# Interleaving the first expert's token transposes with its gate/up matmuls on the tensor engine

A Trainium2 kernel in raw Bass, reviewed for correctness before it was run.

## The reference

~~~python
import math
import jax, jax.numpy as jnp
from jax import lax
import numpy as np
D_MODEL = 2048
BATCH = 1
SEQ = 128
DEPTH = 1
DEC_BATCH = 1
DEC_SEQ = 512
PAST_LEN = 128
GRID_W = 64
N_HEADS = 12
HEAD_DIM = 128
D_ATTN = N_HEADS * HEAD_DIM
D_SSM = 512
SSM_GROUP = 16
N_GROUPS = D_SSM // SSM_GROUP
STATE_DIM = 64
D_MIX = D_ATTN + D_SSM
D_IN = 3 * D_ATTN + D_SSM
WIN_H = 8
WIN_W = 16
Q_COL_BLOCK = 16
K_COL_BLOCK = 32
N_COL_BLOCKS = GRID_W // Q_COL_BLOCK
CTX_Q_BLOCK = 128
N_EXPERTS = 16
EXPERT_FF = 1024
CAPACITY_FACTOR = 2
EPS = 1e-6
NEG_INF = -1e30
kernel_name = "hymba_natten_s5_ec_diffusion_step"
def rmsnorm(x, g):
    xf = x.astype(jnp.float32)
    y = xf * lax.rsqrt(jnp.mean(xf * xf, axis=-1, keepdims=True) + EPS)
    return (y * g.astype(jnp.float32)).astype(x.dtype)
def adaln(cond, w_ada, b_ada):
    m = jax.nn.silu(cond) @ w_ada + b_ada
    return jnp.split(m[:, None, :], 6, axis=-1)
def modulate(x, shift, scale):
    return x * (1 + scale) + shift
def mixer_inputs(h, p):
    B, L, _ = h.shape
    z = h @ p['w_in']
    q = rmsnorm(z[..., :D_ATTN].reshape(B, L, N_HEADS, HEAD_DIM), p['q_norm'])
    k = rmsnorm(z[..., D_ATTN:2 * D_ATTN].reshape(B, L, N_HEADS, HEAD_DIM), p['k_norm'])
    v = z[..., 2 * D_ATTN:3 * D_ATTN].reshape(B, L, N_HEADS, HEAD_DIM)
    u = z[..., 3 * D_ATTN:]
    return q, k, v, u
def context_attention(q, k, v):
    B, L, H, dh = q.shape
    nb = L // CTX_Q_BLOCK
    qb = jnp.moveaxis(q.reshape(B, nb, CTX_Q_BLOCK, H, dh), 1, 0)
    scale = HEAD_DIM ** -0.5
    def block(qi):
        s = jnp.einsum('bqhd,bkhd->bhqk', qi, k).astype(jnp.float32) * scale
        pr = jax.nn.softmax(s, axis=-1).astype(v.dtype)
        return jnp.einsum('bhqk,bkhd->bqhd', pr, v)
    o = lax.map(block, qb)
    return jnp.moveaxis(o, 0, 1).reshape(B, L, H * dh)
def _col_tables():
    j = np.arange(N_COL_BLOCKS)
    k_start = np.clip(j * Q_COL_BLOCK - WIN_W // 2, 0, GRID_W - K_COL_BLOCK)
    key_cols = k_start[:, None] + np.arange(K_COL_BLOCK)[None, :]
    q_cols = j[:, None] * Q_COL_BLOCK + np.arange(Q_COL_BLOCK)[None, :]
    cs = np.clip(q_cols - WIN_W // 2, 0, GRID_W - WIN_W)
    kc = key_cols[:, None, :]
    mask = (kc >= cs[..., None]) & (kc < cs[..., None] + WIN_W)
    dc_idx = np.clip(kc - q_cols[..., None], -(WIN_W - 1), WIN_W - 1) + (WIN_W - 1)
    return key_cols, mask, dc_idx
def neighbourhood_attention(q, k, v, k_ctx, v_ctx, rpb):
    B, L, H, dh = q.shape
    rows = L // GRID_W
    kh = min(WIN_H, rows)
    key_cols, col_mask, dc_idx = _col_tables()
    qg = q.reshape(B, rows, N_COL_BLOCKS, Q_COL_BLOCK, H, dh)
    kg = k.reshape(B, rows, GRID_W, H, dh)
    vg = v.reshape(B, rows, GRID_W, H, dh)
    rpb_cols = rpb[:, :, dc_idx]
    mask = jnp.asarray(col_mask)[:, :, None, :]
    scale = HEAD_DIM ** -0.5
    n_loc = kh * K_COL_BLOCK
    def row_block(r):
        rs = jnp.clip(r - kh // 2, 0, rows - kh)
        kr = lax.dynamic_slice_in_dim(kg, rs, kh, axis=1)[:, :, key_cols]
        vr = lax.dynamic_slice_in_dim(vg, rs, kh, axis=1)[:, :, key_cols]
        qr = lax.dynamic_index_in_dim(qg, r, axis=1, keepdims=False)
        s_loc = jnp.einsum('bjqhd,bijkhd->bhjqik', qr, kr).astype(jnp.float32) * scale
        dr_idx = rs + jnp.arange(kh) - r + (WIN_H - 1)
        bias = jnp.transpose(rpb_cols[:, dr_idx], (0, 2, 3, 1, 4))
        s_loc = jnp.where(mask, s_loc + bias.astype(jnp.float32), NEG_INF)
        s_loc = s_loc.reshape(B, H, N_COL_BLOCKS, Q_COL_BLOCK, n_loc)
        s_ctx = jnp.einsum('bjqhd,bkhd->bhjqk', qr, k_ctx).astype(jnp.float32) * scale
        pr = jax.nn.softmax(jnp.concatenate([s_loc, s_ctx], axis=-1), axis=-1).astype(v.dtype)
        p_loc = pr[..., :n_loc].reshape(B, H, N_COL_BLOCKS, Q_COL_BLOCK, kh, K_COL_BLOCK)
        o = (jnp.einsum('bhjqik,bijkhd->bjqhd', p_loc, vr)
             + jnp.einsum('bhjqk,bkhd->bjqhd', pr[..., n_loc:], v_ctx))
        return o.reshape(B, GRID_W, H * dh)
    o = lax.map(row_block, jnp.arange(rows))
    return jnp.moveaxis(o, 0, 1).reshape(B, L, H * dh)
def ssm_discretize(p):
    a = lax.complex(p['ssm_a_re'].astype(jnp.float32), p['ssm_a_im'].astype(jnp.float32))
    dt = jnp.exp(p['ssm_log_dt'].astype(jnp.float32))[..., None]
    a_bar = jnp.exp(a * dt)
    b = lax.complex(p['ssm_b_re'].astype(jnp.float32), p['ssm_b_im'].astype(jnp.float32))
    b_bar = ((a_bar - 1) / a)[..., None] * b
    return a_bar, b_bar
def _ssm_combine(e1, e2):
    a1, b1 = e1
    a2, b2 = e2
    return a1 * a2, a2 * b1 + b2
def ssm_scan(uc, a_bar, b_bar, reverse):
    bu = jnp.einsum('blgc,gpc->blgp', uc, b_bar)
    a = jnp.broadcast_to(a_bar[None, None], (1, uc.shape[1]) + a_bar.shape)
    return lax.associative_scan(_ssm_combine, (a, bu), axis=1, reverse=reverse)
def s5_states(u, p, h0):
    B, L, _ = u.shape
    a_bar, b_bar = ssm_discretize(p)
    uc = u.astype(jnp.float32).reshape(B, L, N_GROUPS, SSM_GROUP).astype(jnp.complex64)
    hs = []
    for direction in range(2):
        a_cum, h = ssm_scan(uc, a_bar[direction], b_bar[direction], reverse=(direction == 1))
        if h0 is not None:
            h = h + a_cum * h0[:, direction][:, None]
        hs.append(h)
    return hs
def s5_readout(hs, u, p):
    B, L, _ = u.shape
    c = lax.complex(p['ssm_c_re'].astype(jnp.float32), p['ssm_c_im'].astype(jnp.float32))
    uf = u.astype(jnp.float32)
    y = p['ssm_d'].astype(jnp.float32) * uf
    for direction in range(2):
        y = y + jnp.einsum('blgp,gcp->blgc', hs[direction], c[direction]).real.reshape(B, L, D_SSM)
    g = jax.nn.gelu(y)
    out = g * jax.nn.sigmoid(g @ p['w_glu'].astype(jnp.float32) + p['b_glu'].astype(jnp.float32))
    return out.astype(u.dtype)
def expert_choice_ffn(x, p):
    B, L, D = x.shape
    cap = CAPACITY_FACTOR * L // N_EXPERTS
    aff = jax.nn.softmax((x @ p['w_router']).astype(jnp.float32), axis=-1)
    g, idx = lax.top_k(jnp.swapaxes(aff, 1, 2), cap)
    bidx = jnp.arange(B)[:, None, None]
    xs = x[bidx, idx]
    h = (jax.nn.silu(jnp.einsum('becd,edf->becf', xs, p['w_gate']))
         * jnp.einsum('becd,edf->becf', xs, p['w_up']))
    y = jnp.einsum('becf,efd->becd', h, p['w_down']) * g[..., None].astype(x.dtype)
    return jnp.zeros_like(x).at[bidx, idx].add(y)
def context_layer(x, mod, p):
    sh1, sc1, g1, sh2, sc2, g2 = mod
    h = modulate(rmsnorm(x, p['norm1']), sh1, sc1)
    q, k, v, u = mixer_inputs(h, p)
    attn = context_attention(q, k, v)
    hs = s5_states(u, p, None)
    finals = jnp.stack([hs[0][:, -1], hs[1][:, 0]], axis=1)
    ssm = s5_readout(hs, u, p)
    x = x + g1 * (jnp.concatenate([attn, ssm], axis=-1) @ p['w_out'])
    h = modulate(rmsnorm(x, p['norm2']), sh2, sc2)
    x = x + g2 * expert_choice_ffn(h, p)
    return x, k, v, finals
def latent_layer(x, mod, k_ctx, v_ctx, h0, p):
    sh1, sc1, g1, sh2, sc2, g2 = mod
    h = modulate(rmsnorm(x, p['norm1']), sh1, sc1)
    q, k, v, u = mixer_inputs(h, p)
    attn = neighbourhood_attention(q, k, v, k_ctx, v_ctx, p['rpb'])
    ssm = s5_readout(s5_states(u, p, h0), u, p)
    x = x + g1 * (jnp.concatenate([attn, ssm], axis=-1) @ p['w_out'])
    h = modulate(rmsnorm(x, p['norm2']), sh2, sc2)
    x = x + g2 * expert_choice_ffn(h, p)
    return x
def setup_inputs(seed: int = 0) -> dict:
    key = jax.random.key(seed)
    ks = jax.random.split(key, 32)
    f32 = jnp.float32
    def nrm(k, shape, s):
        return jax.random.normal(k, shape, f32) * s
    G, P = N_GROUPS, STATE_DIM
    n = jnp.arange(P, dtype=f32)
    return {
        "x_prompt": nrm(ks[0], (BATCH, SEQ, D_MODEL), 1.0),
        "x_sample": nrm(ks[1], (DEC_BATCH, DEC_SEQ, D_MODEL), 1.0),
        "cache_k": nrm(ks[2], (DEC_BATCH, DEPTH, PAST_LEN, N_HEADS, HEAD_DIM), 1.0),
        "cache_v": nrm(ks[3], (DEC_BATCH, DEPTH, PAST_LEN, N_HEADS, HEAD_DIM), 1.0),
        "state_ssm_re": nrm(ks[4], (DEC_BATCH, DEPTH, 2, G, P), 0.5),
        "state_ssm_im": nrm(ks[5], (DEC_BATCH, DEPTH, 2, G, P), 0.5),
        "c": nrm(ks[6], (DEC_BATCH, D_MODEL), 1.0),
        "c_ctx": nrm(ks[7], (D_MODEL,), 1.0),
        "w_ada": nrm(ks[8], (DEPTH, D_MODEL, 6 * D_MODEL), 0.5 * D_MODEL ** -0.5),
        "b_ada": nrm(ks[9], (DEPTH, 6 * D_MODEL), 0.02),
        "norm1_g": 1.0 + nrm(ks[10], (DEPTH, D_MODEL), 0.02),
        "norm2_g": 1.0 + nrm(ks[11], (DEPTH, D_MODEL), 0.02),
        "w_in": nrm(ks[12], (DEPTH, D_MODEL, D_IN), D_MODEL ** -0.5),
        "q_norm_g": 1.0 + nrm(ks[13], (DEPTH, HEAD_DIM), 0.02),
        "k_norm_g": 1.0 + nrm(ks[14], (DEPTH, HEAD_DIM), 0.02),
        "rel_pos_bias": nrm(ks[15], (DEPTH, N_HEADS, 2 * WIN_H - 1, 2 * WIN_W - 1), 0.5),
        "ssm_a_re": -0.5 + nrm(ks[16], (DEPTH, 2, G, P), 0.01),
        "ssm_a_im": math.pi * n + nrm(ks[17], (DEPTH, 2, G, P), 0.01),
        "ssm_log_dt": jax.random.uniform(ks[18], (DEPTH, 2, G), f32, math.log(0.001), math.log(0.1)),
        "ssm_b_re": nrm(ks[19], (DEPTH, 2, G, P, SSM_GROUP), SSM_GROUP ** -0.5),
        "ssm_b_im": nrm(ks[20], (DEPTH, 2, G, P, SSM_GROUP), SSM_GROUP ** -0.5),
        "ssm_c_re": nrm(ks[21], (DEPTH, 2, G, SSM_GROUP, P), P ** -0.5),
        "ssm_c_im": nrm(ks[22], (DEPTH, 2, G, SSM_GROUP, P), P ** -0.5),
        "ssm_d": nrm(ks[23], (DEPTH, D_SSM), 0.5),
        "w_glu": nrm(ks[24], (DEPTH, D_SSM, D_SSM), D_SSM ** -0.5),
        "b_glu": nrm(ks[25], (DEPTH, D_SSM), 0.02),
        "w_out": nrm(ks[26], (DEPTH, D_MIX, D_MODEL), D_MIX ** -0.5),
        "w_router": nrm(ks[27], (DEPTH, D_MODEL, N_EXPERTS), D_MODEL ** -0.5),
        "w_expert_gate": nrm(ks[28], (DEPTH, N_EXPERTS, D_MODEL, EXPERT_FF), D_MODEL ** -0.5),
        "w_expert_up": nrm(ks[29], (DEPTH, N_EXPERTS, D_MODEL, EXPERT_FF), D_MODEL ** -0.5),
        "w_expert_down": nrm(ks[30], (DEPTH, N_EXPERTS, EXPERT_FF, D_MODEL), EXPERT_FF ** -0.5),
    }
def reference(x_prompt, x_sample, cache_k, cache_v, state_ssm_re, state_ssm_im, c, c_ctx,
              w_ada, b_ada, norm1_g, norm2_g, w_in, q_norm_g, k_norm_g, rel_pos_bias,
              ssm_a_re, ssm_a_im, ssm_log_dt, ssm_b_re, ssm_b_im, ssm_c_re, ssm_c_im,
              ssm_d, w_glu, b_glu, w_out, w_router, w_expert_gate, w_expert_up, w_expert_down):
    xp = x_prompt
    xs = x_sample
    ks_out, vs_out, hre_out, him_out = [], [], [], []
    for l in range(DEPTH):
        p = dict(norm1=norm1_g[l], norm2=norm2_g[l], w_in=w_in[l], q_norm=q_norm_g[l],
                 k_norm=k_norm_g[l], rpb=rel_pos_bias[l], ssm_a_re=ssm_a_re[l],
                 ssm_a_im=ssm_a_im[l], ssm_log_dt=ssm_log_dt[l], ssm_b_re=ssm_b_re[l],
                 ssm_b_im=ssm_b_im[l], ssm_c_re=ssm_c_re[l], ssm_c_im=ssm_c_im[l],
                 ssm_d=ssm_d[l], w_glu=w_glu[l], b_glu=b_glu[l], w_out=w_out[l],
                 w_router=w_router[l], w_gate=w_expert_gate[l], w_up=w_expert_up[l],
                 w_down=w_expert_down[l])
        mod_ctx = adaln(c_ctx[None, :], w_ada[l], b_ada[l])
        mod_lat = adaln(c, w_ada[l], b_ada[l])
        xp, k_l, v_l, h_l = context_layer(xp, mod_ctx, p)
        ks_out.append(k_l)
        vs_out.append(v_l)
        hre_out.append(jnp.real(h_l))
        him_out.append(jnp.imag(h_l))
        h0 = lax.complex(state_ssm_re[:, l].astype(jnp.float32), state_ssm_im[:, l].astype(jnp.float32))
        xs = latent_layer(xs, mod_lat, cache_k[:, l], cache_v[:, l], h0, p)
    new_cache_k = jnp.stack(ks_out, axis=1)
    new_cache_v = jnp.stack(vs_out, axis=1)
    new_state_re = jnp.stack(hre_out, axis=1)
    new_state_im = jnp.stack(him_out, axis=1)
    return (xp, xs, new_cache_k, new_cache_v, new_state_re, new_state_im)
_drawn_inputs = setup_inputs
def setup_inputs(seed=0):
    import zlib
    import numpy as np
    out = dict(_drawn_inputs(seed))
    spreads = {}
    factors = {'cache_k': 3.801,
     'cache_v': 3.13,
     'state_ssm_re': 3.573,
     'state_ssm_im': 3.532,
     'norm1_g': 2.946,
     'norm2_g': 7.852,
     'q_norm_g': 8.0,
     'k_norm_g': 2.847,
     'rel_pos_bias': 5.431,
     'ssm_a_re': 19.059,
     'ssm_c_re': 3.299,
     'ssm_c_im': 3.23,
     'w_glu': 6.728,
     'b_glu': 52.402}
    for name, (base, spread) in spreads.items():
        noise = np.random.default_rng([zlib.crc32(name.encode()), seed]).standard_normal(out[name].shape)
        drawn = base * np.exp(spread * noise) if base else spread * noise
        out[name] = __import__('jax').numpy.asarray(drawn.astype(out[name].dtype))
    for name, factor in factors.items():
        out[name] = (out[name] * factor).astype(out[name].dtype)
    return out
~~~

## The kernel before

This version passed the check below.

Parts that the change does not touch are left out, as marked.

~~~python
from contextlib import ExitStack, contextmanager
import math
import numpy as np
import concourse.bass as bass
from concourse import mybir
F32 = mybir.dt.float32
U32 = mybir.dt.uint32
ALU = mybir.AluOpType
ACT = mybir.ActivationFunctionType
AX = mybir.AxisListType.X
P = 128
D = 2048
KT = D // P
N_CTX = 128
N_LAT = 512
TOK = N_CTX + N_LAT
TT = TOK // P
GRID_W = 64
ROWS = N_LAT // GRID_W
HEADS = 12
HD = 128
D_ATTN = HEADS * HD
D_SSM = 512
STATE = 64
SSM_C = 16
MIX_T = (D_ATTN + D_SSM) // P
EXPERTS = 16
FF = 1024
CAP_L = 2 * N_LAT // EXPERTS
CAP_C = 2 * N_CTX // EXPERTS
SLOTS = CAP_L + CAP_C
EPS = 1e-6
NEG = -1e30
RPB_W = 31
RPB_H = 15
SPAN = 7 * RPB_W + 32 + 16
RPB_PAD = 16
BANK = 512
ADA_RING = 4
ADA_PIECES = 16
KEY_START = [0, 64, 192, 256]
VARIANT = [0, 1, 1, 2]
SSM_FIRST, SSM_EACH = 4, 6
BIAS_OFF = [16, 8, 0]
START = 12
RING_SLOTS = 8
LATE_PAIRS = 8
LATE_STEP = 24
NEAR = 4
# ... lines 50 to 68 left out
def trunk_step(nc, t, out):
    ctx = ExitStack()
    with ctx:
        def sb(name, shape, dt=F32):
            return ctx.enter_context(nc.sbuf_tensor(name, shape, dt))
        free = []
        def sem(name):
            return ctx.enter_context(nc.semaphore(name))
# ... lines 77 to 82 left out
        mod_d = nc.dram_tensor("mod_rows", (2, 6 * D), F32, kind="Internal").ap()
        u_d = nc.dram_tensor("u_rows", (TOK, D_SSM), F32, kind="Internal").ap()
        k_d = nc.dram_tensor("k_lags", (4, SSM_C, 8, 240), F32, kind="Internal").ap()
        h2_d = nc.dram_tensor("h2_rows", (TOK, D), F32, kind="Internal").ap()
        PS = ctx.enter_context(nc.psum_tensor("PS", [P, 8 * BANK], F32))
# ... lines 88 to 121 left out
        X_ = take(64 * SSM_C + 16)
        X = X_[:, 0:1024].rearrange("p (g c) -> p g c", c=SSM_C)
# ... lines 124 to 136 left out
        Q = take(22 * P, 64).rearrange("p (n h s) -> p n h s", n=22, h=2)
# ... lines 138 to 146 left out
        BT = take(2048).rearrange("p (e n) -> p e n", e=16)
        W = take(16 * 144).rearrange("p (d i j c) -> p d i j c", d=2, i=8, j=9)
        cs = take(2560).rearrange("p (x e n) -> p x e n", x=2, e=16)
        magT = take(1280).rearrange("p (e n) -> p e n", e=16)
        T = take(1024).rearrange("p (i n) -> p i n", i=8)
# ... lines 152 to 160 left out
        NW = 5
# ... lines 162 to 252 left out
        BLOCKS = [(0, 0), (0, 1), (0, 2), (0, 3), (1, 0), (1, 1), (1, 2), (1, 3), (2, 0), (2, 1), (2, 2), (2, 3),
# ... lines 254 to 263 left out
        RING = RING_SLOTS
# ... lines 265 to 374 left out
        s_ss2 = free_sem("s_ss2")
        s_xsevd = sem("s_xsevd")
        s_x1out = sem("s_x1out")
        s_h2out = [sem(f"s_h2out{i}") for i in range(2)]
# ... lines 379 to 393 left out
        s_xsT = sem("s_xsT")
        s_xsev = sem("s_xsev")
        s_used = free_sem("s_used")
        s_sg = sem("s_sg")
# ... lines 398 to 418 left out
        ORDER = [0, 1, 8, 2, 3, 9, 4, 5, 10, 6, 7, 11]
        USED = [0, 1, 3, 2, 4, 6, 5, 7, 9, 8, 10, 11]
# ... lines 421 to 445 left out
        def _(sp):
# ... lines 447 to 459 left out
            def chunk_used(n):
                if n < 8:
                    sp.wait_ge(*((s_wfree, n + 1) if n < 7 else (s_v, TT)))
                elif n < 32:
                    job, part = n // 4 - 2, n % 4
                    sp.wait_ge(*((s_wfree, 7 + 3 * job + part + 1) if part < 3 else (s_v, TT * (job + 2))))
# ... lines 466 to 468 left out
            def ring(n):
                if n >= NW:
                    chunk_used(n - NW)
                if n < 8:
                    src, k = w_in_v[:, 2 * n:2 * n + 2, 3 * D_ATTN:3 * D_ATTN + D_SSM], 2
                elif n < 32:
                    job, part = n // 4 - 2, n % 4
                    col = 2 * D_ATTN + 256 * job
# ... lines 477 to 633 left out
        def _(act):
# ... lines 635 to 786 left out
            for g in range(6 * TT):
# ... lines 788 to 793 left out
                if 0 <= m < 4:
                    if at_ == 0:
                        a_out(m)
                    elif at_ == 2:
                        k_out(m)
                    elif at_ == 3:
                        toeplitz_in(m)
                    elif at_ == 4:
                        y_out_(m)
                    elif at_ == 5:
                        g_out(m)
                        if m < 3:
# ... lines 806 to 862 left out
            def late(h, first, n):
                for m in range(LATE_STEP * h + first, min(LATE_STEP * h + first + n, 16 * 16)):
# ... lines 865 to 868 left out
                    if k == 0:
                        if p >= 3:
                            act.wait_ge(s_late_mm, (p - 3) // 2 + 1)
                    elif i >= 3:
                        act.wait_ge(s_padd, i - 2)
                    act.activation(prod[i % 3] if k else acc_ctx[p % 3], late_ring[k // 8][:, k % 8, :], ACT.Identity,
# ... lines 875 to 1017 left out
            def tokens_out(e, s, blocks):
                for b in blocks:
                    act.wait_ge(s_xsT, 4 * e + b + 1)
                    rows = bank(6 + b % 2).rearrange("p (k r) -> p k r", k=4)
                    for k in range(4 * b, 4 * b + 4):
                        act.activation(xsT[s][:, k, 0:CAP_L], rows[:, k % 4, 0:P:2], ACT.Identity,
                                       scale=scale_ch[:, 0, k:k + 1], bias=shift_ch[:, 0, k:k + 1])
                        last = act.activation(xsT[s][:, k, CAP_L:SLOTS], rows[:, k % 4, 1:P:8], ACT.Identity,
                                              scale=scale_ch[:, 1, k:k + 1], bias=shift_ch[:, 1, k:k + 1])
                    last.then_inc(s_xsev, 1)
            def hidden(e):
                act.wait_ge(s_used, START + done_gate_up(e))
# ... lines 1030 to 1046 left out
        def _(pe):
# ... lines 1048 to 1053 left out
            def turn_x(i):
                pe.wait_ge(s_xn, i + 1)
                for b in range(4):
                    if i == 4:
                        pe.wait_ge(s_xev, b + 1)
                    elif i:
                        pe.wait_ge(s_xevd, 4 * (i - 1) + b + 1)
                    for k in range(4):
# ... lines 1062 to 1075 left out
            def columns(g, part):
# ... lines 1077 to 1082 left out
                if g == 2:
                    pe.wait_ge(s_tab, 2 + 2 * part)
                elif g == 3 and part == 0:
                    pe.wait_ge(s_tab, 10)
                for b in range(4):
# ... lines 1088 to 1098 left out
            def u_block(k, tiles):
                if k % 2 == 0 and 0 in tiles:
                    landed_chunk(k // 2)
                for tt in tiles:
# ... lines 1103 to 1106 left out
                    if k == KT - 1:
                        last.then_inc(s_v, 1)
                    elif k % 2 and tt == TT - 1:
                        last.then_inc(s_wfree, 1)
            turn_x(0)
# ... lines 1112 to 1192 left out
            def k_(m):
                pe.wait_ge(s_W, m + 1)
                pe.wait_ge(s_z, m + 1)
                for i2 in range(2):
                    for part in range(4):
                        for q in range(4):
# ... lines 1199 to 1203 left out
                            if part == 0:
                                lhs, rhs, at_ = b1, W[:, 1, i, 1:9], 0
                            elif part == 1:
                                lhs, rhs, at_ = b0, W[:, 0, i, 0:1], 112
                            elif part == 2:
                                lhs, rhs, at_ = consts[:, 16 * i:16 * i + 32], diagD[:, m:m + 1], 112
                            else:
# ... lines 1211 to 1242 left out
            for g in range(6 * TT):
# ... lines 1244 to 1254 left out
                if 0 <= m < 4:
                    if at_ == 0:
                        a(m)
                    elif at_ == 1:
                        x_(m)
                    elif at_ == 2:
                        k_(m)
                    elif at_ == 4:
                        y_(m)
                    elif at_ == 5:
                        y_turned(m)
                if g == 27:
# ... lines 1267 to 1272 left out
            def slot(g, k):
# ... lines 1274 to 1297 left out
                if 2 <= k:
                    a, n = k - 2, 5 * g + k - 2
                    pe.wait_ge(s_pTev, n + 1)
                    if a == 0:
                        pe.wait_ge(s_knev, g + 1)
                    elif a == 1 and g + 1 < HEADS:
                        pe.wait_ge(s_kcev, g + 2)
                    if n:
# ... lines 1306 to 1380 left out
                    key_rows(g)
                part(h, 0, False, range(12, 16))
                slot(g, 1)
                part(h, 0, True, range(16))
                slot(g, 2)
                if h >= 1:
                    pe.wait_ge(s_kn, h)
                part(h, 1, False, range(0, 3))
                query_sums(h)
                context_key(h)
                part(h, 1, False, range(3, 4))
                slot(g, 3)
                part(h, 1, False, range(4, 8))
                slot(g, 4)
                part(h, 1, False, range(8, 12))
                slot(g, 5)
                late_sums(h, True)
                part(h, 1, False, range(12, 16))
                slot(g, 6)
                part(h, 1, True, range(16))
            pe.wait_ge(s_padz, 1)
            pe.wait_ge(s_mixu, 4)
            for h in range(HEADS):
                step(h)
            def out_tile(n, tt, ks):
                for k in ks:
                    last = pe.matmul(bank(tt), mix_at(k)[:, tt * P:(tt + 1) * P], w_out_ring[n % 2][:, k, :],
                                     start=(k == 0), stop=(k == HEADS - 1 if n == 0 else k == MIX_T - 1))
                return last
            last_head = HEADS - 1
            others = [k for k in range(MIX_T) if k != last_head]
            pe.wait_ge(s_wout[0], 16)
            pe.wait_ge(s_qn, HEADS)
            out_tile(0, 0, others[0:3])
            key_sums(last_head)
            out_tile(0, 0, others[3:])
            slot(last_head, 0)
            key_rows(last_head)
            pe.wait_ge(s_kn, HEADS)
            for k in range(1, 7):
                tt = (k + 2) // 3
                first = 5 * ((k + 2) % 3)
                out_tile(0, tt, others[first:first + 5])
                slot(last_head, k)
            for tt in range(3):
                pe.wait_ge(s_o, 5 * last_head + tt + 1)
                out_tile(0, tt, [last_head]).then_inc(s_omm, 1)
            pe.wait_ge(s_o, 5 * HEADS)
            for tt in range(3, TT):
                out_tile(0, tt, others + [last_head]).then_inc(s_omm, 1)
            def columns_turned():
                pe.wait_ge(s_n2load, 176)
                turn(bank(5, 5 * KT), column_rows, 5 * KT)
                for i in range(NEAR):
                    last = turn(bank(5, 20, 5 * KT + 20 * i), channel_rows[:, i:BANK:NEAR], 20)
                last.then_inc(s_columns, 1)
            def shifts_summed():
                pe.wait_ge(s_router, ROUTER + 1)
                pe.matmul(bank(6, 32), ones, shift1[:, :], start=True, stop=True).then_inc(s_columns, 1)
            def turned_block(i):
                tt, n = BLOCKS[i]
                pe.wait_ge(s_x1, START + 5 * n + tt + 1)
                if i == 0:
                    pe.wait_ge(s_router, ROUTER + 2)
                if i >= 2:
                    pe.wait_ge(s_h2Tev, i - 1)
                for j in range(4):
                    last = turn(bank(5 + i % 2, P, j * P), x1[:, tt, n * BANK + j * P:n * BANK + (j + 1) * P])
                last.then_inc(s_h2T, 1)
            def logged_block(i):
                tt, n = BLOCKS[i]
                pe.wait_ge(s_h2Tev, i + 1)
                if n == 0 and tt:
                    pe.wait_ge(s_partial, PARTIAL + (tt if tt < 4 else 2))
                if (tt, n) == (4, 0):
                    pe.wait_ge(s_x1, START + 17)
                for j in range(4):
                    dst = bank(7, P, tt * P) if tt < 4 else bank(1, P)
                    last = pe.matmul(dst[32 * j:32 * j + 16, :], router(0 if tt < 4 else 1, 4 * n + j), x1T(i)[:, j, :],
                                     start=(n == 0 and tt in (0, 4)), stop=(n == 3), skip_group_check=True)
                last.then_inc(s_logged, 1)
            def logits(tt):
                pe.wait_ge(s_x1, START + 16)
                pe.wait_ge(s_partial, PARTIAL + tt + 1)
                if tt:
                    pe.wait_ge(s_nmx, tt)
                pe.matmul(bank(0, 16, 16 * tt), partial_logits, fold, start=True, stop=True).then_inc(s_logit, 1)
            def latents_turned():
                pe.wait_ge(s_x1, START + 18)
                for tt in range(4):
                    pe.wait_ge(s_aff, tt + 1)
                    last = turn(bank(2, P, P * tt)[0:EXPERTS, :], aff[:, tt, :])
                last.then_inc(s_affT, 1)
            for n in range(1, 3):
                pe.wait_ge(s_wout[n % 2], 16 * (n // 2 + 1))
                for tt in range(TT):
                    pe.wait_ge(s_x1, START + 5 * n + tt - 4)
                    out_tile(n, tt, range(MIX_T)).then_inc(s_omm, 1)
                    if n == 2 and tt == 1:
                        columns_turned()
                    if n == 2 and tt == 3:
                        shifts_summed()
            def last_tile(tt, ks):
                if 0 in ks:
                    pe.wait_ge(s_x1, START + 15 + tt - 4)
                last = out_tile(3, tt, ks)
                if MIX_T - 1 in ks:
                    last.then_inc(s_omm, 1)
            pe.wait_ge(s_wout[1], 32)
            last_tile(0, range(16))
            for tt in range(1, 4):
                for s in range(5):
                    i = 5 * (tt - 1) + s
                    last_tile(tt, range(3 * s, 3 * s + 3))
                    turned_block(i)
                    if i:
                        logged_block(i - 1)
                    if (tt, s) in ((2, 1), (3, 0), (3, 3)):
                        logits({(2, 1): 0, (3, 0): 1, (3, 3): 2}[tt, s])
                last_tile(tt, range(15, 16))
            last_tile(4, range(0, 3))
            turned_block(15)
            logged_block(14)
            last_tile(4, range(3, 5))
            logged_block(15)
            last_tile(4, range(5, 7))
            logits(3)
            turned_block(16)
            last_tile(4, range(7, 8))
            latents_turned()
            last_tile(4, range(8, 10))
            logged_block(16)
            turned_block(17)
            last_tile(4, range(10, 13))
            logged_block(17)
            last_tile(4, range(13, 16))
            turned_block(18)
            logged_block(18)
            turned_block(19)
            logged_block(19)
            logits(4)
            pe.wait_ge(s_x1, START + 19)
            pe.wait_ge(s_aff, TT)
            turn(bank(3, P)[0:EXPERTS, :], aff[:, 4, :]).then_inc(s_affT, 1)
            pe.wait_ge(s_top, 1)
            turn(bank(2, 16)[0:SLOTS, :], top_v, 16)
            turn(bank(2, 16, 16)[0:SLOTS, :], top_f, 16).then_inc(s_topT, 1)
            def tokens_turned(e, b):
                return 4 * e + b - 1
            def turn_four(e, s, b):
                if e == 0:
                    if b >= 2:
                        pe.wait_ge((s_xsev, s_xsevd)[b % 2], 1)
                elif 4 * e + b >= 6:
                    pe.wait_ge(s_xsev, tokens_turned(e, b) - 2)
                for k in range(4 * b, 4 * b + 4):
                    last = turn(bank(6 + b % 2, P, (k - 4 * b) * P), xs[s][:, k * P:(k + 1) * P])
                last.then_inc(s_xsT, 1)
            def hidden_at(u, f):
                return bank(2 * u, SLOTS, f * SLOTS) if f < 6 else bank(1, SLOTS, (2 * u + f - 6) * SLOTS)
            def landed(r, rounds):
                pe.wait_ge(s_w[r % RING], 16 * (rounds + r // RING + 1))
            def gate_up(s, j, r, rounds):
                landed(r, rounds)
                u = j % 2
                w = w_ring[r % RING].rearrange("p (k b m i) -> p k b i m", k=4, b=4, i=2)
                for k in range(4 * (j // 2), 4 * (j // 2) + 4):
                    for f in range(8):
                        opens = k == 0 and (f == 0 or (f == 6 and u == 0))
                        for h in range(2):
                            last = pe.matmul(hidden_at(u, f)[64 * h:64 * h + 64, :],
                                             w[:, k % 4, f // 2, f % 2, 64 * h:64 * h + 64], xsT[s][:, k, :],
                                             start=opens, stop=(k == KT - 1), skip_group_check=True)
                last.then_inc(s_used, 1)
            def down(e, s, k, r, rounds):
                if k % 2 == 0:
                    landed(r, rounds)
                w = w_ring[r % RING].rearrange("p (k n) -> p k n", k=2)
                for c in range(3):
                    if k == 0:
                        pe.wait_ge(s_ye, START + 6 * (e - 1) + 2 * c + 2)
                    for g, first, n, col in ((0, 0, 32, c), (1, 32, 32, c), (2, 64, 16, c), (3, 32 * c, 32 if c < 2 else 16, 3)):
                        last = pe.matmul(bank(3 + c)[32 * g:32 * g + n, :], actT[s][:, k, first:first + n],
                                         w[:, k % 2, col * BANK:(col + 1) * BANK], start=(k == 0), stop=(k == 7))
                if k % 2 == 1:
                    last.then_inc(s_used, 1)
            def expert(e, s, r0, rounds, tokens):
                pe.wait_ge(s_hh, START + 2 * e)
                for j in range(9):
                    if j < 8 and j % 2 == 0:
                        pe.wait_ge(s_xsev, tokens_turned(e, j // 2))
                    if j < 8:
                        gate_up(s, j, r0 + ORDER.index(j), rounds)
                    if j:
                        down(e - 1, 1 - s, j - 1, r0 + ORDER.index(8 + (j - 1) // 2), rounds)
                    if tokens is not None and j % 2 == 1:
                        if j == 1:
                            pe.wait_ge(s_gath[1 - s], tokens)
                        turn_four(e + 1, 1 - s, j // 2)
            pe.wait_ge(s_gath[0], 32)
            for b in range(4):
                turn_four(0, 0, b)
            pe.wait_ge(s_xsev, 2)
            pe.wait_ge(s_xsevd, 2)
            for j in range(8):
                gate_up(0, j, j, 0)
                if j % 2 == 1:
                    if j == 1:
                        pe.wait_ge(s_gath[1], 32)
                    turn_four(1, 1, j // 2)
            for e in range(1, EXPERTS):
                expert(e, e % 2, 12 * e - 4, 0, 32 * ((e + 1) // 2 + 1) if e + 1 < EXPERTS else None)
            def last_down(k, c):
                dst = last_bank(c)
                w = w_ring[(12 * EXPERTS - 4 + k // 2) % RING].rearrange("p (k n) -> p k n", k=2)
                for g, first, n, col in ((0, 0, 32, c), (1, 32, 32, c), (2, 64, 16, c), (3, 32 * c, 32 if c < 2 else 16, 3)):
                    last = pe.matmul(dst[32 * g:32 * g + n, :], actT[1][:, k, first:first + n],
                                     w[:, k % 2, col * BANK:(col + 1) * BANK], start=(k == 0), stop=(k == 7))
                return last
            pe.wait_ge(s_hh, START + 2 * EXPERTS)
            for k in range(6):
                if k % 2 == 0:
                    landed(12 * EXPERTS - 4 + k // 2, 0)
                for c in range(3):
                    last_down(k, c)
            landed(12 * EXPERTS - 1, 0)
            for c in range(3):
                last_down(6, c)
                last_down(7, c).then_inc(s_used, 1)
        @block.vector
        def _(dve):
            ch = Chain(dve, s_dve)
            TT_, TS_, STT = dve.tensor_tensor, dve.tensor_scalar, dve.scalar_tensor_tensor
            dve.wait_ge(s_pt, 1)
            dve.tensor_copy(pcol[:, :], bank(7, 58)).then_inc(s_pcol, 1)
            dve.memset(cT_wide, 0.0).then_inc(s_pcol, 1)
            dve.wait_ge(s_pcol, 1)
            ch.link(TS_(q_gain[:, :], q_gain_raw, HD ** -0.5, None, ALU.mult))
            dve.memset(eps[:, :], EPS).then_inc(s_pcol, 1)
            ch.link(TS_(b_scale_c, b_scale_c, 1.0, None, ALU.add))
            dve.wait_ge(s_const, 16)
            ch.link(dve.tensor_reduce(eye16, ident.rearrange("p (i c) -> p c i", c=SSM_C), AX, ALU.add))
            for m in range(4):
                ch.mark(TS_(diagD[:, m], eye16, ssm_d_c[:, m:m + 1], None, ALU.mult))
            dve.tensor_reduce(sel[:, :], ident.rearrange("p (q r) -> p r q", q=4)[:, 0:2, :], AX, ALU.add).then_inc(s_pcol, 1)
            def discretised():
                dve.wait_ge(s_rows, 80)
                dve.wait_ge(s_ract, 1)
                r = r_tmp
                dt = r[0][:, 0:1]
                ch.mark(TS_(r[3], r_aim, dt, None, ALU.mult))
                TS_(r[1], r_are, dt, None, ALU.mult).then_inc(s_rdve, 1)
                ch.wait()
                MAGIC = 1.5 * 2.0 ** 23
                C1 = 6.28125
                C2 = float(np.float32(np.floor((2 * math.pi - C1) * 2 ** 21) / 2 ** 21))
                C3 = 2 * math.pi - C1 - C2
                ch.link(TS_(r[5], r[3], 1 / (2 * math.pi), MAGIC, ALU.mult, ALU.add))
                ch.link(TS_(r[5], r[5], MAGIC, None, ALU.subtract))
                ch.link(STT(r[4], r[5], -C1, r[3], ALU.mult, ALU.add))
                ch.link(STT(r[4], r[5], -C2, r[4], ALU.mult, ALU.add))
                ch.link(STT(r[4], r[5], -C3, r[4], ALU.mult, ALU.add))
                ch.link(TS_(r[4], r[4], 3.1415925, -3.1415925, ALU.min, ALU.max))
                ch.link(STT(r[5], r[4], -1.0, r[4], ALU.mult, ALU.max))
                TS_(r[5], r[5], -1.0, math.pi / 2, ALU.mult, ALU.add).then_inc(s_rdve, 1)
                dve.wait_ge(s_ract, 5)
                dve.wait_ge(s_rdve, 2)
                ch.mark(TT_(Q[:, 0, 0], r[2], r[7], ALU.mult))
                ch.mark(TT_(Q[:, 8, 1], r[2], r[6], ALU.mult))
                ch.mark(TT_(r[12], r_are, r_are, ALU.mult))
                ch.link(TT_(r[13], r_aim, r_aim, ALU.mult))
                ch.mark(TS_(r[8], Q[:, 0, 0], 1.0, None, ALU.subtract))
                ch.link(TT_(r[12], r[12], r[13], ALU.add))
                ch.mark(dve.reciprocal(r[12], r[12]))
                ch.mark(TT_(r[10], r[8], r_are, ALU.mult))
                ch.mark(TT_(r[13], Q[:, 8, 1], r_aim, ALU.mult))
                ch.mark(TT_(r[11], Q[:, 8, 1], r_are, ALU.mult))
                ch.link(TT_(r[8], r[8], r_aim, ALU.mult))
                ch.mark(TT_(r[10], r[10], r[13], ALU.add))
                ch.link(TT_(r[11], r[11], r[8], ALU.subtract))
                ch.mark(TT_(Q[:, 16, 0], r[10], r[12], ALU.mult))
                ch.mark(TT_(Q[:, 16, 1], r[10], r[12], ALU.mult))
                ch.mark(TT_(Q[:, 17, 1], r[11], r[12], ALU.mult))
                ch.link(TT_(r[9], r[11], r[12], ALU.mult))
                TS_(Q[:, 17, 0], r[9], -1.0, None, ALU.mult).then_inc(s_rdve, 1)
            def x_norm(i):
                dve.wait_ge(s_nroot, 1 if i < 2 else 2)
                ch.link(dve.reciprocal(small[:, 32 + i:33 + i], small[:, 24 + i:25 + i]))
                TS_(x_rows[i], x_rows[i], small[:, 32 + i:33 + i], None, ALU.mult).then_inc(s_xn, 1)
            def x_turned(i):
                for b in range(4):
                    dve.wait_ge(s_xt, 4 * i + b + 1)
                    dve.tensor_copy(hT[:, 4 * b:4 * b + 4, i * P:(i + 1) * P], bank(b).rearrange("p (k t) -> p k t", k=4))\
                        .then_inc(s_xevd, 1)
            x_norm(0)
            x_norm(1)
            x_turned(0)
            x_norm(2)
            x_turned(1)
            x_norm(3)
            x_norm(4)
            x_turned(2)
            for g in range(4):
                if g == 1:
                    discretised()
                for part in range(2):
                    n = 2 * g + part
                    dve.wait_ge(s_ada_mm, 2 * n + 2)
                    if g:
                        dve.wait_ge(s_cols, n - 1)
                    dve.tensor_copy(ada_rows[part], bank(5 + part)).then_inc(s_arow, 1)
                    dve.wait_ge(s_cols, n + 1)
                    cols = bank(7, 8).rearrange("p (k c) -> p c k", c=2)
                    bias = (b_scale_c, b_shift_c)[part][:, 4 * g:4 * g + 4].unsqueeze(1).to_broadcast([P, 2, 4])
                    dst = (scale1, shift1)[part][:, :].rearrange("p (c k) -> p c k", c=2)[:, :, 4 * g:4 * g + 4]
                    if part == 0:
                        ch.link(TT_(dst, cols, bias, ALU.add))
                        TT_(dst, dst, norm1_c[:, 4 * g:4 * g + 4].unsqueeze(1).to_broadcast([P, 2, 4]), ALU.mult)\
                            .then_inc(s_mods, 1)
                    else:
                        TT_(dst, cols, bias, ALU.add).then_inc(s_mods, 1)
                dve.wait_ge(s_mods, 2 * g + 2)
                dve.wait_ge(s_xevd, 12)
                dve.wait_ge(s_xev, 4)
                for k in range(4 * g, 4 * g + 4):
                    TS_(hT[:, k, 0:N_LAT], hT[:, k, 0:N_LAT], scale1[:, 16 + k:17 + k], shift1[:, 16 + k:17 + k], ALU.mult,
                        ALU.add).then_inc(s_hlat, 1)
            def groups(x, m):
                return x.rearrange("p (d m i) -> p d m i", d=2, m=4)[:, :, m, :]
            def input_rows():
                dve.wait_ge(s_tab, 10)
                raw = [bank(4 + 2 * x, 1024).rearrange("p (c g) -> p g c", c=SSM_C) for x in range(2)]
                f = [x.unsqueeze(2).to_broadcast([P, 64, SSM_C]) for x in (Df, If)]
                x_flat = X
                scr = [A1[:, 1024 * x:1024 * x + 1024].rearrange("p (g c) -> p g c", c=SSM_C) for x in range(2)]
                dve.wait_ge(s_rawT, 2)
                ch.mark(TT_(x_flat, raw[0], f[0], ALU.mult))
                ch.mark(TT_(scr[0], raw[1], f[1], ALU.mult))
                ch.mark(TT_(Xs, raw[1], f[0], ALU.mult))
                TT_(scr[1], raw[0], f[1], ALU.mult).then_inc(s_bbar, 2)
                ch.wait()
                dve.wait_ge(s_bbar, 2)
                ch.mark(TT_(x_flat, x_flat, scr[0], ALU.add))
                ch.mark(TT_(Xs, Xs, scr[1], ALU.subtract))
                ch.link(TT_(mh0, mag8, H0, ALU.mult))
            def input_matrices(m):
                if m:
                    dve.wait_ge(s_Hb, m)
                else:
                    dve.wait_ge(s_qrows, 2)
                for d in range(2):
                    g = slice(32 * d + 8 * m, 32 * d + 8 * m + 8)
                    dst, tmp = [A[:, 1024 * d:1024 * d + 1024].rearrange("p (i s c) -> p i s c", i=8, s=8) for A in (A2, A1)]
                    for to, tab, src in ((dst, D9, X), (tmp, I9, Xs)):
                        power = tab[:, g, d:d + 8][:, :, ::-1].unsqueeze(3).to_broadcast([P, 8, 8, SSM_C])
                        ch.mark(TT_(to, src[:, g, :].unsqueeze(2).to_broadcast([P, 8, 8, SSM_C]), power, ALU.mult))
                ch.wait()
                TT_(A2[:, 0:2048], A2[:, 0:2048], A1[:, 0:2048], ALU.add).then_inc(s_Bp, 1)
            def reversed_u(m):
                dve.wait_ge(s_Uev, m + 1)
                ch.mark(dve.tensor_copy(Ur[:, :, 0:64][:, :, ::-1], U[:, :, 0:64]))
                dve.tensor_copy(Ur[:, :, 64:80][:, :, ::-1], U[:, :, 64:80]).then_inc(s_Ur, 1)
            def states(m):
                if m == 0:
                    ch.mark(dve.memset(Hb[:, 0:8, 64], 0.0))
                    ch.mark(dve.memset(Hb[:, 8:16, 79], 0.0))
                z1, z2 = A1[:, 0:1280], A1[:, 1280:2560]
                G, Gs = A2[:, 0:1280], A2[:, 1280:2560]
                cos, S = [cs[:, x].rearrange("p e n -> p (e n)") for x in range(2)]
                dve.wait_ge(s_x_in, m + 1)
                dve.wait_ge(s_cs, m + 1)
                def two_banks(x):
                    return x[:, 0:960].rearrange("p (b n) -> p b n", b=2)
                for dst, tab, b in ((z1, cos, 2), (z2, S, 5)):
                    ch.mark(TT_(two_banks(dst), bank(b, 1024).rearrange("p (b n) -> p b n", b=2)[:, :, 0:480], two_banks(tab),
                                ALU.mult))
                    last = TT_(dst[:, 960:1280], bank(b + 2, 320), tab[:, 960:1280], ALU.mult)
                    if b == 2:
                        ch.mark(last)
                last.then_inc(s_z, 1)
                ch.wait()
                dve.wait_ge(s_z, m + 1)
                ch.link(TT_(z1, z1, z2, ALU.add))
                first = z1.rearrange("p (d i n) -> p d i n", d=2, i=8)[:, :, :, 0]
                ch.link(TT_(first, first, groups(mh0, m), ALU.add))
                ch.link(dve.tensor_tensor_scan(G, magT.rearrange("p e n -> p (e n)"), z1, 0.0, ALU.mult, ALU.add))
                ch.mark(dve.tensor_copy(Gs[64:P, :], G[0:64, :]))
                ch.mark(dve.tensor_copy(Gs[0:64, :], G[64:P, :]))
                ch.link(TT_(z1, G, cos, ALU.mult))
                ch.link(TT_(z2, Gs, S, ALU.mult))
                p1, p2 = [x.rearrange("p (d i n) -> p d i n", d=2, i=8) for x in (z1, z2)]
                H = Hb.rearrange("p (d i) n -> p d i n", d=2)
                TT_(groups(fin[:, :], m), p1[:, :, :, 79], p2[:, :, :, 79], ALU.subtract).then_inc(s_fin, 1)
                if m:
                    dve.wait_ge(s_y, m)
                for d, to, n0 in ((0, H[:, 0, :, 1:64], 0), (0, H[:, 0, :, 65:80], 64),
                                  (1, H[:, 1, :, 0:63][:, :, ::-1], 0), (1, H[:, 1, :, 64:79][:, :, ::-1], 64)):
                    n = to.shape[2]
                    ch.mark(TT_(to, p1[:, d, :, n0:n0 + n], p2[:, d, :, n0:n0 + n], ALU.subtract))
                ch.mark(dve.tensor_copy(H[:, 0, :, 0], groups(H0, m)[:, 0]))
                ch.link(dve.tensor_copy(H[:, 1, :, 63], groups(H0, m)[:, 1]))
                dve.sem_inc(s_Hb, 1)
            input_rows()
            input_matrices(0)
            for m in range(4):
                reversed_u(m)
                states(m)
                if m < 3:
                    input_matrices(m + 1)
            dve.wait_ge(s_glu, 4)
# ... lines 1791 to 1840 left out
            def late(h, first, n):
                for m in range(LATE_STEP * h + first, min(LATE_STEP * h + first + n, 16 * 16)):
# ... lines 1843 to 1846 left out
                    if k == 0:
                        ch.link(TS_(acc_bank, w, c, None, ALU.mult))
                    elif k == 7:
                        STT(acc_bank, w, c, acc_bank, ALU.mult, ALU.add).then_inc(s_lated, 1)
                        dve.wait_ge(s_lated, 2 * p + 1)
                    elif k == 15:
                        if p >= 2:
                            dve.wait_ge(s_late_mm, p // 2)
# ... lines 1855 to 1996 left out
            for b in (1, 3):
                dve.wait_ge(s_xsT, b + 1)
                rows = bank(7).rearrange("p (k r) -> p k r", k=4)
                for k in range(4 * b, 4 * b + 4):
                    TS_(xsT[0][:, k, 0:CAP_L], rows[:, k % 4, 0:P:2], scale_ch[:, 0, k:k + 1], shift_ch[:, 0, k:k + 1],
                        ALU.mult, ALU.add)
                    last = TS_(xsT[0][:, k, CAP_L:SLOTS], rows[:, k % 4, 1:P:8], scale_ch[:, 1, k:k + 1], shift_ch[:, 1, k:k + 1],
                               ALU.mult, ALU.add)
                last.then_inc(s_xsevd, 1)
            dve.wait_ge(s_gate2, 32)
            def hidden(e, s):
# ... lines 2008 to 2045 left out
        def _(pool):
            ch = Chain(pool, s_pool)
            TT_ = pool.tensor_tensor
# ... lines 2049 to 2217 left out
def kernel(**inputs):
# ... lines 2219 to 2248 left out
    t = {n: nc.dram_tensor(f"in_{n}", v.shape, _mybir.dt.from_np(v.dtype), kind="ExternalInput").ap()
         for n, v in arrays.items()}
    shapes = {"y": (TOK, D), "new_k": (P, D_ATTN), "new_v": (P, D_ATTN), "st_re": (32, P), "st_im": (32, P)}
    out = {n: nc.dram_tensor(f"out_{n}", s, F32, kind="ExternalOutput").ap() for n, s in shapes.items()}
# ... lines 2253 to 2260 left out
~~~

## The change

The tensor engine used to transpose all four token blocks of expert 0, wait for all four evacuations, and only then start expert 0's gate/up matmuls. The new schedule transposes two blocks, starts gate/up as soon as the first block is in `xsT[0]`, and slots blocks 2 and 3 in after steps 0 and 2. Each pair of gate/up steps waits only for the block it reads. Expert 1's transposes move to after steps 3, 5 and 7, so the tensor engine no longer idles while ACT and DVE evacuate banks 6 and 7.

~~~diff
--- before.py
+++ after.py
@@ -1577,18 +1577,23 @@
                         if j == 1:
                             pe.wait_ge(s_gath[1 - s], tokens)
                         turn_four(e + 1, 1 - s, j // 2)
             pe.wait_ge(s_gath[0], 32)
-            for b in range(4):
-                turn_four(0, 0, b)
-            pe.wait_ge(s_xsev, 2)
-            pe.wait_ge(s_xsevd, 2)
+            turn_four(0, 0, 0)
+            turn_four(0, 0, 1)
             for j in range(8):
+                if j % 2 == 0:
+                    pe.wait_ge((s_xsev, s_xsevd)[j // 2 % 2], j // 4 + 1)
                 gate_up(0, j, j, 0)
-                if j % 2 == 1:
-                    if j == 1:
+                if j in (0, 2):
+                    turn_four(0, 0, 2 + j // 2)
+                if j in (3, 5):
+                    if j == 3:
                         pe.wait_ge(s_gath[1], 32)
-                    turn_four(1, 1, j // 2)
+                    turn_four(1, 1, j // 2 - 1)
+                elif j == 7:
+                    turn_four(1, 1, 2)
+                    turn_four(1, 1, 3)
             for e in range(1, EXPERTS):
                 expert(e, e % 2, 12 * e - 4, 0, 32 * ((e + 1) // 2 + 1) if e + 1 < EXPERTS else None)
             def last_down(k, c):
                 dst = last_bank(c)
~~~

## The check

The check is the build for the chip, then a run in the instruction-level simulator with its race detector on. The run must end, and the outputs must be finite and agree with the reference within bounds. The ways it can end:

A. it passes
B. a data race: two accesses to the same memory (SBUF, PSUM or DRAM) that nothing orders, a PSUM bank conflict among them
C. a semaphore race: a wait that different increments can meet, or an increment or clear that is not ordered with a wait and can change what the wait sees
D. deadlock or hang: instructions wait on each other for ever, whether the build finds the cycle, the simulator stops, or the run times out
E. NaN or inf turns up in an output or on the way
F. wrong values: finite, but they differ from the reference by more than the check allows
G. a read of memory that was never written or still holds another tile's data, or an access out of bounds
H. the build refuses the kernel: no space, an operand or instruction that the hardware rules do not allow, or a check of the builder such as low-precision accumulation
I. the chip stops the program with an error

## The review, before the run

**Counts.** For expert 0, ACT evacuates blocks 0 and 2 from bank 6 and raises `s_xsev` to 1, then 2. DVE evacuates blocks 1 and 3 from bank 7 (`for b in (1, 3):`) and raises `s_xsevd` to 1, then 2. From expert 1 on, ACT's count after block (e, b) is `4 * e + b - 1`, so (1,0) gives 3 and (1,1) gives 4.

**Reads of `xsT[0]`.** The new wait is `pe.wait_ge((s_xsev, s_xsevd)[j // 2 % 2], j // 4 + 1)`.
- j=0 waits `s_xsev`≥1, for block 0 (k 0..3).
- j=2 waits `s_xsevd`≥1, for block 1 (k 4..7).
- j=4 waits `s_xsev`≥2, for block 2.
- j=6 waits `s_xsevd`≥2, for block 3.

Each matches the k range that `gate_up` reads, so this side is right.

**Banks 6 and 7 within expert 0.** `turn_four(0, 0, 2)` after j=0 needs block 0 out of bank 6, and its own `e == 0` branch waits `s_xsev`≥1. `turn_four(0, 0, 3)` after j=2 waits `s_xsevd`≥1. Both are safe.

**Banks 6 and 7 from expert 0 to expert 1.** This is the place that deserves the least trust. `turn_four` waits for expert 1 only under `elif 4 * e + b >= 6`, so (1,0) and (1,1), with values 4 and 5, wait for nothing. That was sound before, because `pe.wait_ge(s_xsev, 2)` and `pe.wait_ge(s_xsevd, 2)` stood ahead of the loop. Both lines are now gone.
- After j=3, PE runs `turn_four(1, 1, 0)`, which writes bank 6. Bank 6 last held block (0,2), which ACT reads before raising `s_xsev` to 2. By then PE has waited only for `s_xsev`≥1, `s_xsevd`≥1, the weight slots and `s_gath[1]`. The wait for `s_xsev`≥2 comes at j=4, after the write.
- After j=5, PE runs `turn_four(1, 1, 1)`, which writes bank 7. Bank 7 last held block (0,3), which DVE reads before raising `s_xsevd` to 2. That wait comes at j=6, again after the write.

**Can another path order them?** `s_gath[1]` signals the gather into `xs[1]`, which has no visible reason to follow the evacuation of expert 0's block 2. `landed` covers slots 0..7, the first fill of the ring, with no reuse. `s_xsT` runs from PE to the evacuators, which is the wrong direction. Nothing shown closes either pair.

**Timing.** Three `gate_up` calls of 64 matmuls each separate the transpose of (0,2) from the overwrite of bank 6, and the same number separate (0,3) from the overwrite of bank 7. The evacuation of eight small ops has probably ended in simulated time, so the values would likely be right. A detector that follows semaphore order still sees a PSUM write and a read by another engine with nothing between them. The Trainium skill's PSUM page says an unsynchronised PE write beside an ACT or DVE access in one bank and quadrant is a hardware collision.

**Lesser exposure.** The `gate_up` for j=1 now writes bank 2 before any `s_xsevd` wait. Any DVE read of the transposed top-k values in bank 2 is ordered only by the gather chain, and those lines are not shown.

**Deadlock.** `turn_four(1, 1, 2)` waits `s_xsev`≥3 and `turn_four(1, 1, 3)` waits ≥4. ACT supplies both from blocks transposed earlier. All eight `s_used` increments precede these waits, so `hidden(0)` on ACT can run too. No cycle was found.

**Accumulation.** Gate/up groups live in banks 0 to 2 and the transposes in 6 and 7. The interleaving clears no open group's written-bits, and the order of k is unchanged.

**Later experts.** (2,0) waits `s_xsev`≥5, which is (1,2). This is correct and unchanged.

Chances: A 7%, B 88%, C 1%, D 1%, E 0.5%, F 1%, G 1%, H 0.3%, I 0.2%.

Forecast: B.

## The result

The version failed with a data race.

~~~text
PsumBankConflict: PSUM bank conflict (core 0): PE WRITE(PS) and the earlier Activation READ(PS) both use PSUM bank 6, partitions 0-31, and nothing orders them: the earlier instruction is Activation instruction #907 and engine PE is only synchronized with Activation instructions through #899. Two engines may not access one 2048-byte PSUM bank within the same 32-partition quadrant at the same time, reads included and whether or not their bytes overlap (here partitions 0-127 on Activation and 0-127 on PE): the bank is one single-ported RAM per partition and the hardware does not arbitrate. On trn2 the NEFF runs to completion and NRT reports TRAINIUM_NC_ERROR_TYPE_PSUM_COLLISION (NRT_EXEC_COMPLETED_WITH_ERR, code 1004), a colliding read can return corrupted data and a colliding Activation or DVE write is mostly dropped; measured for every pairing of a PE write, an Activation read or write and a DVE read or write in one block, clean across quadrants and across banks. Order the two with a semaphore wait, or put them on different banks. (neuron-cc's scheduler fences such pairs, in a pass concourse does not run; Tile serializes the accesses to each PSUM bank.)
Prior Instruction I-2574 : ACT Activation out=[dt.float32@hT__set+944:[[10240, 128], [1, 16]]] in=[dt.float32@PS_set+3457:[[4096, 128], [8, 16]], dt.float32@small_set+59:[[64, 128], [1, 1]], dt.float32@small_set+27:[[64, 128], [1, 1]], 0] func=ActivationFunctionType.Identity  update:S[s_xsev]++1
Current Instruction I-7373 :  PE Matmult wait:S[s_gath1]>=32 out=[dt.float32@PS_set+3072:[[4096, 128], [1, 128]]] in=[dt.float32@consts_set:[[352, 128], [1, 128]], dt.float32@mixT__set+4096:[[10880, 128], [1, 128]]] start_tensor_calc=True stop_tensor_calc=True is_transpose=True tile_size=(128, 128) tile_position=(0, 0) 
~~~

## The repair

A later version passed the same check. Against the failing version:

~~~diff
--- before.py
+++ after.py
@@ -1525,19 +1525,21 @@
             pe.wait_ge(s_top, 1)
             turn(bank(2, 16)[0:SLOTS, :], top_v, 16)
             turn(bank(2, 16, 16)[0:SLOTS, :], top_f, 16).then_inc(s_topT, 1)
             def tokens_turned(e, b):
                 return 4 * e + b - 1
             def turn_four(e, s, b):
                 if e == 0:
                     if b >= 2:
                         pe.wait_ge((s_xsev, s_xsevd)[b % 2], 1)
-                elif 4 * e + b >= 6:
+                elif e == 1 and b < 2:
+                    pe.wait_ge((s_xsev, s_xsevd)[b], 2)
+                else:
                     pe.wait_ge(s_xsev, tokens_turned(e, b) - 2)
                 for k in range(4 * b, 4 * b + 4):
                     last = turn(bank(6 + b % 2, P, (k - 4 * b) * P), xs[s][:, k * P:(k + 1) * P])
                 last.then_inc(s_xsT, 1)
             def hidden_at(u, f):
                 return bank(2 * u, SLOTS, f * SLOTS) if f < 6 else bank(1, SLOTS, (2 * u + f - 6) * SLOTS)
             def landed(r, rounds):
                 pe.wait_ge(s_w[r % RING], 16 * (rounds + r // RING + 1))
             def gate_up(s, j, r, rounds):
~~~

## Why

**The fault.** Banks 6 and 7 hold the token transposes in turn, through `bank(6 + b % 2, P, (k - 4 * b) * P)`. A new transpose may overwrite a bank only after its previous block has been read out.

In `turn_four`, expert 0 has its own branch. Every other case is guarded by `elif 4 * e + b >= 6`. For (e, b) = (1, 0) and (1, 1) the sum is 4 and 5, so neither takes a wait there.

Before the change, both cases relied on lines outside the function. `pe.wait_ge(s_xsev, 2)` and `pe.wait_ge(s_xsevd, 2)` stood ahead of the loop over `j`, so all four blocks of expert 0 were evacuated before any transpose of expert 1. The change removed those two lines and replaced them with `pe.wait_ge((s_xsev, s_xsevd)[j // 2 % 2], j // 4 + 1)`. That line protects the reads of `xsT[0]`, but it reaches the value 2 only at j=4 (`s_xsev`) and j=6 (`s_xsevd`).

PE's order around bank 6 is:
1. After j=0, `turn_four(0, 0, 2)` waits for `s_xsev` at 1 and writes block (0,2) to bank 6. ACT then reads it.
2. At j=2, PE waits for `s_xsevd` at 1.
3. After j=3, PE waits for `s_gath[1]` and `turn_four(1, 1, 0)` writes bank 6.
4. Only at j=4 does PE wait for `s_xsev` at 2.

**The message.** ACT's read starts at PS column 3457, which is 6·512 + 3·128 + 1. It takes 16 elements at step 8, so it is `rows[:, k % 4, 1:P:8]` with k % 4 = 3, the closing activation of a block. It carries `update:S[s_xsev]++1`. Its output offset 944 is 11·80 + 64, which is k=11, the end of block 2, if `xsT[0]` starts at offset 0 of that buffer.

PE "is only synchronized with Activation instructions through #899", and the read is #907. The gap of eight is one block: four values of k, two activations each. So #899 fits the increment of block 0 and #907 that of block 2. The PE instruction writes column 3072, the start of bank 6, and carries `S[s_gath1]>=32`, so it is the first transpose of `turn_four(1, 1, 0)`.

**The second pair.** `turn_four(1, 1, 1)` after j=5 overwrites bank 7, last filled by (0,3), while DVE's `s_xsevd` at 2 is awaited only at j=6. The run stopped at bank 6, so this pair was never reported. By the code shown it has the same hole.

**The repair.** The new branch `elif e == 1 and b < 2:` with `pe.wait_ge((s_xsev, s_xsevd)[b], 2)` closes both pairs. For b=0, PE waits until ACT has finished (0,2) in bank 6. For b=1, it waits until DVE has finished (0,3) in bank 7. Each increment sits on the last evacuation of its block, so this is a true ordering and a cure.

The change from `elif 4 * e + b >= 6` to `else` alters nothing: it covers (1,2), (1,3) and every e ≥ 2, exactly the old set, with the same value. The new schedule of gate/up and transposes stays as it was, and the repaired version passed with it.

**Not settled.** No timing is shown, so the evidence does not say whether the read and the write would have overlapped in time.

## On a chip

It would do harm whenever ACT's evacuation of block (0,2) ran late enough to meet the transpose: the PSUM skill page says PE writing a bank and quadrant that ACT is reading raises a collision error (status 1004) and that the colliding read mostly gets wrong data; a write that lands wholly before the read would replace expert 0's tokens with expert 1's. Three `gate_up` calls of 64 matmuls lie between the two transposes that share the bank, so an overlap may be rare, but nothing in the code excludes it; no chip run is shown.

## The review in hindsight

The review forecast B and named the reported pair: PE's `turn_four(1, 1, 0)` against ACT's evacuation of (0,2) in bank 6. The deciding step was to evaluate the guard `4 * e + b >= 6` for the two smallest cases, find that 4 and 5 take no wait, and ask which removed lines had covered them. It then tested `s_gath[1]`, `landed` and `s_xsT` as other possible orderings and found that none served. It also found the bank 7 pair, which the repair treats alike.

The suspicion about bank 2 at j=1 was left open. The repaired version keeps that order and passed, so the check finds nothing there.

## What to carry to other kernels

When a blanket wait ahead of a loop is split into finer ones, list everything the old wait ordered: the reads of the finished data, and also every later overwrite of the buffers it had been read from. Evaluate a conditional wait such as `4 * e + b >= 6` at its smallest cases, because the cases it skips may depend on a wait somewhere else. In PSUM, guard by bank, and check that the wait on the previous reader comes before the new write in program order.
